# A change to a kernel

A Trainium2 kernel in raw Bass. Each change is traced through the code before it is run; then its result is given, and at the end why.

## The inputs

From the reference program:

~~~python
D_MODEL = 1024
BATCH = 1
SEQ = 256
DEPTH = 1
GRID_W = 64
CTX_LEN = 256
MLA_HEADS = 8
MLA_NOPE = 64
MLA_ROPE = 32
MLA_QK = MLA_NOPE + MLA_ROPE
MLA_V = 64
Q_LORA = 384
KV_LORA = 256
NA_HEADS = 8
NA_DIM = 64
NA_WIN_H = 8
NA_WIN_W = 16
MIX_WIDTH = MLA_HEADS * MLA_V + NA_HEADS * NA_DIM
Q_COLS = Q_LORA + NA_HEADS * NA_DIM
KV_COLS = KV_LORA + MLA_ROPE + 2 * NA_HEADS * NA_DIM
N_GROUPS = 4
EXPERTS_PER_GROUP = 4
N_EXPERTS = N_GROUPS * EXPERTS_PER_GROUP
TOP_K_IN_GROUP = 2
D_EXPERT = 512
Q_BLOCK = 128
ROPE_THETA = 10000.0
NORM_EPS = 1e-6
MASK_VALUE = -1e30
CHUNK = 64
D_MIX = D_MODEL
HEAD_DIM = 64
N_HEADS_A = 8
N_HEADS_B = 8
D_A = N_HEADS_A * HEAD_DIM
D_B = N_HEADS_B * HEAD_DIM
SG_BLOCK = 128
D_FF = 2816
CONV_W = 3
EPS = 1e-6
D_IN = 2 * D_A + 3 * D_B + N_HEADS_B
_drawn_inputs = setup_inputs
def setup_inputs(seed=0):
    out = dict(first_inputs(seed))
    for name, value in second_inputs(seed + 1).items():
        if name != "x":
            out[name + "_2"] = value
    return out
def setup_inputs(seed=0):
    import zlib
    import numpy as np
    out = dict(_drawn_inputs(seed))
    spreads = {}
    factors = {'b_mod': 2.728,
     'norm_attn_g': 8.0,
     'norm_ffn_g': 4.956,
     'q_a_norm_g': 8.0,
     'kv_a_norm_g': 8.0,
     'na_rel_bias': 4.467,
     'b_router_group': 8.0,
     'b_router_expert': 8.0,
     'norm_mix_g_2': 3.508,
     'sg_ln_g_2': 7.938,
     'norm_ffn_g_2': 11.191,
     'b_conv_2': 22.955,
     'norm_final_g_2': 21.554,
     'sg_b_2': 3.254}
    for name, (base, spread) in spreads.items():
        noise = np.random.default_rng([zlib.crc32(name.encode()), seed]).standard_normal(out[name].shape)
        drawn = base * np.exp(spread * noise) if base else spread * noise
        out[name] = __import__('jax').numpy.asarray(drawn.astype(out[name].dtype))
    for name, factor in factors.items():
        out[name] = (out[name] * factor).astype(out[name].dtype)
    return out
~~~

## The kernel

This version passes the check below. Parts that the changes do not touch are left out, as marked.

~~~python
from contextlib import ExitStack
import concourse.bass as bass
from concourse import mybir
P = 128
T = 256
D = 1024
KD = D // P
NT = T // P
H = 8
HD = 64
QK = 96
NOPE, ROPE = 64, 32
QL, KVL = 384, 256
# ... lines 14 to 18 left out
EPS = 1e-6
# ... lines 20 to 25 left out
SLOTS = 6
SLOT = 4096
# ... lines 28 to 34 stand in the diff
L_IN2 = L_MOE + 3 * NE
L_OUT2 = L_IN2 + 5
L_UP = L_OUT2 + 2
N_UP = NP // 2
L_DOWN = L_UP + N_UP
N_DOWN = (NP + 3) // 4
# ... lines 41 to 47 stand in the diff
        return (3, 4, 5, 2, 3,  4, 5)[n - L_IN2]
    if n < L_DOWN:
        return 2 + (n - L_UP) % 2
    return (4, 5, 3, 2, 4, 5)[n - L_DOWN]
def last_in_slot(n):
    before = [m for m in range(n) if slot_of(m) == slot_of(n)]
    return before[-1] if before else None
def landed_count(n):
    first = L_IN2 if n >= L_IN2 else 0
    return 16 * sum(1 for m in range(first, n + 1) if slot_of(m) == slot_of(n))
def columns(widths):
    at, out = 0, {}
    for name, w in widths:
        out[name] = at
        at += w
    return out, at
VEC, NVEC = columns([("c", 16), ("b_mod", 48), ("g_attn", 8), ("g_ffn", 8), ("g_qa", 3), ("g_kva", 2),
# ... lines 65 to 83 stand in the diff
BANK2 = [0, 1, 2, 3, 5, 4, 0, 1, 4, 5, 0, 6, 4, 5, 6, 7, 6, 7, 6, 7]
SG_BANK = (2, 3)
# ... lines 86 to 89 left out
def chunks(prod, loads, narrow):
    out = []
    for n, (kind, i, _e) in enumerate(prod):
        if kind in narrow:
            first, cols = narrow[kind]
            out.append((loads[kind], 0, KD, first + i * cols, cols, n))
        elif kind in loads and i == 0:
# ... lines 97 to 99 left out
CHUNK1 = chunks(PROD, {"ql": L_QL, "kvl": L_KVL, "naq": L_NAQ, "nak": L_NAK, "nav": L_NAV},
# ... lines 101 to 112 left out
def copied(prod, n):
    e = prod[n][2]
    return e, sum(1 for p in prod[:n + 1] if p[2] == e)
# ... lines 116 to 126 left out
def block_pair_kernel(nc, xT_d, ctxT_d, vec_d, row_d, con_d, w_mod, w_in, w_uq, w_ukv, bias_d, w_out,
                      wr_d, w_gate, w_up, w_down, w_in2, wf_d, sgw_d, w_out2, w_up2, w_down2, gfin_d, out_d):
    with ExitStack() as ctx:
        def sb(name, shape):
            return ctx.enter_context(nc.sbuf_tensor(name, shape, F32))
        def sem(name):
            return ctx.enter_context(nc.semaphore(name))
        banks = [ctx.enter_context(nc.psum_tensor(f"banks{i}", [P, 2, 512], F32)) for i in range(4)]
        bank = [banks[i // 2][:, i % 2, :] for i in range(8)]
        with ExitStack() as first:
            def sb_first(name, shape):
                return first.enter_context(nc.sbuf_tensor(name, shape, F32))
            ring = sb_first("ring", [P, SLOTS, SLOT])
# ... lines 140 to 142 left out
            arena = sb_first("arena", [P, 9216])
        with ExitStack() as early:
            def sb_early(name, shape):
                return early.enter_context(nc.sbuf_tensor(name, shape, F32R))
            sb_early("below_slot_2", [P, 2, SLOT])
            hT_lo = sb_early("hT_lo", [P, KD, 2 * T])
            sb_early("below_big", [P, 3 * SLOT + 2 * KD * T])
            hT_hi = sb_early("hT_hi", [P, KD, 2 * T])
        def sb_r(name, shape):
            return ctx.enter_context(nc.sbuf_tensor(name, shape, F32R))
# ... lines 153 to 160 left out
        xT = sb("xT", [P, KD, T])
        att = sb("att", [P, 4, 512])
        con = sb("con", [P, NCON])
# ... lines 164 to 166 left out
        rstd = sb("rstd", [P, 512])
# ... lines 168 to 172 left out
        mod = sb("mod", [P, 48, 2])
        A1 = sb("A1", [P, KD, 2])
# ... lines 175 to 183 left out
        ctxT = osb[:, :, :].rearrange("p a (b t) -> p (a b) t", t=T)
        hT = arena[:, 0:4096].rearrange("p (k t) -> p k t", t=2 * T)
# ... lines 186 to 193 left out
        modp = mixT[:, :, :].rearrange("p a t -> p (a t)")
# ... lines 195 to 205 left out
        naq = arena[:, 4096:5120].rearrange("p (i t) -> p i t", t=T)
        nak = arena[:, 5120:7168].rearrange("p (i t) -> p i t", t=2 * T)
        nav = arena[:, 7168:9216].rearrange("p (j n) -> p j n", n=512)
# ... lines 209 to 221 left out
        kr = mixT[:, 4:6, :].rearrange("p a t -> p (a t)")
# ... lines 223 to 227 left out
        ident = con[:, CON["ident"]:CON["ident"] + P]
        tri = con[:, CON["tri"]:CON["tri"] + P]
        upper = con[:, CON["upper"]:CON["upper"] + P]
        upper_ones = con[:, CON["upper"]:CON["upper"] + 2 * P]
        ones = con[:, CON["ones"]:CON["ones"] + P]
        namask = con[:, CON["namask"]:CON["namask"] + 64]
        same, turn, rot = (con[:, CON[name]:CON[name] + P] for name in ("same", "turn", "rot"))
        cos, sin = (con[:, CON[name]:CON[name] + T] for name in ("cos", "sin"))
# ... lines 236 to 242 stand in the diff
            return big[:, 3072 + 512 * (h % 2):3584 + 512 * (h % 2)].rearrange("p (j t) -> p j t", t=T)
        def chunk_src(chunk, c):
            load, k, nk, col, cols, _ = chunk[c]
            width = {L_QL: QL, L_KVL: 288}.get(load, 512)
            w = ring[:, slot_of(load), 0:KD * width].rearrange("p (k n) -> p k n", k=KD)
            return w[:, k:k + nk, col:col + cols]
        def chunk_part(part, chunk, c):
            _, _, nk, _, cols, _ = chunk[c]
# ... lines 251 to 256 left out
        def down_half_of(d, half):
            at = (2 * (d % 2) + half) * D
# ... lines 259 to 262 left out
        def v_(name, i, n=1):
            return vec[:, VEC[name] + i:VEC[name] + i + n]
# ... lines 265 to 267 left out
        mod_streamed, mod_copied, mod_picked = sem("mod_streamed"), sem("mod_copied"), sem("mod_picked")
        mod_first = sem("mod_first")
        in_x, in_ctx, in_vec, in_con, in_row = sem("in_x"), sem("in_ctx"), sem("in_vec"), sem("in_con"), sem("in_row")
# ... lines 271 to 277 stand in the diff
        normed = sem("normed")
        in_rest, inv2 = sem("in_rest"), sem("inv2")
        in_wf, f_part, f_copied = sem("in_wf"), sem("f_part"), sem("f_copied")
        spread, y_made = sem("spread"), sem("y_made")
        shifted, shifted_lo = sem("shifted"), sem("shifted_lo")
        chunk_hi, chunk_lo = [sem(f"chunk_hi{i}") for i in range(2)], [sem(f"chunk_lo{i}") for i in range(2)]
        strip_read = sem("strip_read")
        prod_ready, prod_a, prod_d = sem("prod_ready"), sem("prod_a"), sem("prod_d")
# ... lines 286 to 317 left out
                                                        sem("row_out"))
        out_done = sem("out_done")
# ... lines 320 to 327 stand in the diff
                return chunk_lo[0], max(c for c in range(len(CHUNK1)) if CHUNK1[c][0] == n) + 1
            if n < L_MOD2:
                return prod_ready, product(PROD, *{L_UQ: ("uq", 3), L_UKV: ("vm", 3)}[n])
# ... lines 331 to 334 left out
            if n < L_OUT2:
                return chunk_lo[1], max(c for c in range(len(CHUNK2)) if CHUNK2[c][0] == n) + 1
# ... lines 337 to 342 stand in the diff
        def yacc(m):
            return bank[4 + m // 2][:, (m % 2) * T:(m % 2 + 1) * T]
# ... lines 345 to 351 left out
        NORM_STEP, SUMMED, NORMED, SQUARED = [0, 2, 3, 4], [0, None, 2, 3], [0, None, 16, 24], [None, None, 0, 8]
        TAIL = 4
# ... lines 354 to 359 stand in the diff
            def issue(n, src, cols=SLOT):
# ... lines 361 to 379 stand in the diff
            issue(L_NAV, *w_in_part("nav"))
            issue(L_UQ, w_uq, 3 * 768)
            issue(L_UKV, w_ukv, 2 * 1024)
# ... lines 383 to 386 left out
            def expert_loads(i, before=None):
                for j in range(6):
                    n = L_MOE + j
                    if before is None:
                        sp.wait_ge(*((proj_out, KD) if slot_of(n) < 3 else through(last_in_slot(n))))
                    else:
                        sp.wait_ge(used, before + (j + 1))
                    src = (w_gate, w_up, w_down)[j // 2][i * 2 + j % 2]
                    sp.dma_start(ring[:, slot_of(n), :], src).then_inc(landed[slot_of(n)], 16)
# ... lines 396 to 398 left out
            sp.wait_ge(turns_ready, 1)
# ... lines 400 to 404 left out
            for n in range(5):
                if n < 4:
                    sp.wait_ge(used, more * 48 + (43, 44, 45, 48)[n])
# ... lines 408 to 412 left out
            with sp.Fori(0, (N_UP - 1) // 2 - 1) as i:
                for e in range(2):
                    sp.wait_ge(wide_lo, i * 8 + (4 * e + 4))
                    sp.dma_start(ring[:, slot_of(L_UP + e), :], w_up2[i * 2 + (2 + e)]
                                 ).then_inc(landed2[slot_of(L_UP + e)], 16)
# ... lines 418 to 421 left out
            for q in range(NT):
                for half in range(2):
                    cols = slice(half * 512, (half + 1) * 512)
                    sp.wait_ge(row_out, 2 * q + half + 1)
                    sp.dma_start(out_d[q * P:(q + 1) * P, cols], outtok[:, q, cols]).then_inc(out_done, 16)
# ... lines 427 to 432 stand in the diff
            pool.wait_ge(kr_done, 1)
            for h in range(4):
                nc.gpsimd.tensor_copy(kT[rope_rows(h), h:H:4, :],
                                      kr[rope_rows(h), :].unsqueeze(1).broadcast_to([32, 2, 512]))
# ... lines 437 to 459 left out
            pool.wait_ge(prod2_a, copied(PROD2, at2("nck", 3))[1])
# ... lines 461 to 466 left out
            pool.dma_start(g_row, gfin_d.broadcast_to([P, D])).then_inc(in_gfin, 16)
        @block.scalar
        def _(act):
            steps = [0]
            def link(ins):
                steps[0] += 1
                ins.then_inc(astep, 1)
                act.wait_ge(astep, steps[0])
            act.dma_start(vec[:, :], vec_d).then_inc(in_vec, 16)
            act.dma_start(con[:, 0:CON_FIRST], con_d[:, 0:CON_FIRST]).then_inc(in_con, 16)
            act.wait_ge(in_vec, 16)
            act.wait_ge(mod_first, 2)
# ... lines 479 to 508 stand in the diff
                act.wait_ge(prod_ready, n + 1)
                scale = 1.0
                if kind == "ql":
# ... lines 512 to 525 left out
                elif kind == "kn":
                    nc.scalar.activation(kT[nope_rows(0), 2 * i, :], src[nope_rows(0), :], ACT.Copy)
                    dst, src = kT[nope_rows(1), 2 * i + 1, :], src[nope_rows(1), :]
# ... lines 529 to 539 stand in the diff
                    nc.scalar.activation(rq, rq, ACT.Sqrt).then_inc(lat_std, 1)
                    nc.scalar.activation(rkv, rkv, ACT.Sqrt).then_inc(lat_std, 1)
                for c in chunks_after(CHUNK1, n):
# ... lines 543 to 557 left out
            def pair_copies(s):
                q = PAIRS[s][2]
                for e in range(2):
# ... lines 561 to 563 left out
                    nc.scalar.activation(ptT1[:, e, :, q * P:(q + 1) * P],
                                         bank[4 + e].rearrange("p (j t) -> p j t", t=P), ACT.Copy).then_inc(A["pt"], 1)
            for s in range(LAST + 2):
# ... lines 567 to 574 left out
                if s == 13:
                    act.wait_ge(mod_streamed, N_MOD)
                    nc.scalar.activation(modp2, bank[7], ACT.Copy).then_inc(mod_copied, 1)
# ... lines 578 to 604 left out
            def norm(r, updated, after):
                prefetch(ACT.Sqrt)
                for k in range(KD):
                    act.wait_ge(updated, k + 1)
                    nc.scalar.activation(sq[:, k, :], xT[:, k, :], ACT.Square).then_inc(squared, 1)
                    after(k)
                act.wait_ge(var, NORM_STEP[r] + 1)
                nc.scalar.activation(rs[:, 0:2], rs[:, 0:2], ACT.Sqrt).then_inc(std, 1)
# ... lines 613 to 734 left out
            def up_hi(j, half):
                nc.scalar.activation(granule(w_hi, j, half), up_half_of(j, half), ACT.Copy).then_inc(wide_hi, 1)
            def down_hi(d, half):
                if d % 2 == 0 and half == 0:
                    act.wait_ge(landed2[slot_of(L_DOWN + d // 2)], landed_count(L_DOWN + d // 2))
                nc.scalar.activation(w_hi[:, d % 2, half, :], down_half_of(d, half), ACT.Copy).then_inc(wide_hi, 1)
            def hidden_hi(at, b, n):
                act.wait_ge(hid_done, n)
                nc.scalar.activation(hid_hi[:, at, :], yconv[:, b, 1, :], ACT.Copy).then_inc(hid_hi_done, 1)
            def after_out2(m):
# ... lines 745 to 747 left out
                elif m < 6:
                    if m == 4:
                        act.wait_ge(landed2[slot_of(L_UP)], landed_count(L_UP))
                    up_hi(0, m - 4)
            norm(3, resid2, after_out2)
            for k in range(KD):
                act.wait_ge(normed, NORMED[3] + k + 1)
                nc.scalar.activation(h2_hi[:, k, :], h2[:, k, :], ACT.Copy).then_inc(h2_hi_done, 1)
            for half in range(2):
                up_hi(1, half)
            def pair(i, j, first=False, last=False):
# ... lines 759 to 771 left out
                for g in range(2):
                    at = i * 4 + (j + 22 * g)
                    nc.scalar.activation(yconv[:, b, g, :], bank[j % 4][:, g * T:(g + 1) * T], ACT.Identity,
                                         bias=vec[:, bass.ds(at + VEC["b_conv"], 1)],
                                         scale=vec[:, bass.ds(at + (VEC["w_conv"] + 88), 1)]).then_inc(conv0, 1)
# ... lines 777 to 791 left out
            for q in range(NT):
# ... lines 793 to 796 left out
                act.wait_ge(row_var, q + 1)
                nc.scalar.activation(rs[:, 4 + q:5 + q], rs[:, 4 + q:5 + q], ACT.Sqrt).then_inc(row_std, 1)
# ... lines 799 to 805 stand in the diff
                arrive(n)
                w = slot(n, KD)
                for k in range(KD):
                    g = 32 * (k % 4)
                    last = nc.tensor.matmul(bank[b][g:g + 32, :], cs[:, k, C_AT - row:C_AT - row + 32], w[:, k, :],
                                            start=(first and k < 4), stop=(final and k >= 4), skip_group_check=True)
                last.then_inc(mod_streamed, 1)
# ... lines 813 to 844 stand in the diff
                last.then_inc(lat_ss, 1)
                for k in range(2):
                    last = nc.tensor.matmul(bank[5][:, :], ones, attf[:, 768 + 512 * k:1280 + 512 * k],
# ... lines 848 to 860 stand in the diff
                                                start=(part is w_hi and x is x_hi and k == 0),
                                                stop=(x is x_lo and k == KD - 1))
                return last
# ... lines 864 to 875 left out
            def strip_product(stage, chunk, cs_, dst, x_hi, x_lo, release=None, ks=range(KD)):
                for k in ks:
                    c = cs_[k // 2]
                    if k % 2 == 0:
                        pe.wait_ge(chunk_hi[stage], c + 1)
                        pe.wait_ge(chunk_lo[stage], c + 1)
# ... lines 882 to 885 left out
                    last = nc.tensor.matmul(dst, x_lo[:, k, :], chunk_part(w_hi, chunk, c)[:, k % 2, :],
                                            start=False, stop=(k == KD - 1))
# ... lines 888 to 894 stand in the diff
                bank_free(PROD, n, prod_a, prod_d)
                dst = bank[n % 4]
                if kind in loads and i == 0:
                    arrive(loads[kind])
# ... lines 899 to 911 stand in the diff
                elif kind in ("uq", "ur"):
# ... lines 913 to 916 left out
                    at = (i if kind == "uq" else 4 + i) * P
# ... lines 918 to 925 left out
                elif kind == "vm":
                    w = ring[:, slot_of(L_UKV), 0:2048].rearrange("p (k n) -> p k n", k=2)
                    for k in range(2):
# ... lines 929 to 935 stand in the diff
                elif kind == "rotq":
                    pe.wait_ge(prod_a, copied(PROD, UQ_FIRST)[1])
                    pe.wait_ge(prod_d, copied(PROD, UQ_FIRST + 1)[1])
# ... lines 939 to 979 left out
            pe.wait_ge(prod_a, total(PROD, "A"))
            pe.wait_ge(prod_d, total(PROD, "D"))
# ... lines 982 to 1004 left out
            def pair_values(i):
# ... lines 1006 to 1009 left out
                for j in range(4):
                    for e in range(2):
                        last = nc.tensor.matmul(bank[6][HD * e:HD * (e + 1), 0:T],
                                                v[:, j, (2 * hp + e) * HD:(2 * hp + e + 1) * HD], ptT1[:, e, j, :],
                                                start=(j == 0), stop=(j == 3))
                last.then_inc(A["pv"], 1)
            def picks():
                pe.wait_ge(mod_copied, 5)
                for t in range(4):
                    last = nc.tensor.matmul(bank[7][:, 8 * t:8 * t + 8], modp2[:, t * P:(t + 1) * P], pick8,
                                            start=True, stop=True)
                last.then_inc(mod_picked, 1)
            def out_part(stage, chunk, c, m, ks):
                high, low = chunk_part(w_hi, chunk, c + m), chunk_part(w_lo, chunk, c + m)
# ... lines 1024 to 1029 left out
            def out_split(stage, c, m):
                pe.wait_ge(chunk_hi[stage], c + m + 1)
                pe.wait_ge(chunk_lo[stage], c + m + 1)
# ... lines 1033 to 1036 left out
            def turn_x(k):
                pe.wait_ge(resid, k + 1)
                for q in range(NT):
                    last = nc.tensor.matmul(xtok(q, k // 4)[:, (k % 4) * P:(k % 4 + 1) * P], xT[:, k, q * P:(q + 1) * P],
                                            ident, is_transpose=True, start=(k % 4 == 0), stop=(k % 4 == 3),
# ... lines 1042 to 1236 left out
            def product2(kind, i, parts=None):
# ... lines 1238 to 1241 left out
                done = True
# ... lines 1243 to 1247 left out
                elif kind in STRIPS2:
                    parts = range(4) if parts is None else parts
                    done = 3 in parts
# ... lines 1251 to 1253 left out
                elif kind in ("q", "k"):
                    parts = range(3) if parts is None else parts
                    done = 2 in parts
# ... lines 1257 to 1262 left out
                elif kind == "nck":
                    for j in range(2):
# ... lines 1265 to 1267 left out
                        last = nc.tensor.matmul(dst[:, j * T + P:(j + 1) * T], lf[:, 1, h:h + 1].broadcast_to([P, P]),
                                                upper, start=False, stop=True)
# ... lines 1270 to 1365 left out
            def seed(q, ks):
                for k in ks:
                    nc.tensor.matmul(ytok(q, k // 4)[:, (k % 4) * P:(k % 4 + 1) * P], xT[:, k, q * P:(q + 1) * P],
                                     ident, is_transpose=True, start=(k % 4 == 0), stop=False, skip_group_check=True)
# ... lines 1370 to 1433 left out
        def _(dve):
            steps = [0]
            def link(ins):
                steps[0] += 1
                ins.then_inc(vstep, 1)
                dve.wait_ge(vstep, steps[0])
            V = nc.vector
            def bc(ap, axis, shape):
                return ap.unsqueeze(axis).broadcast_to(shape)
            def low_part(dst, src, high):
                return V.tensor_tensor(dst, src, high.bitcast(F32), ALU.subtract)
            def chunk_to_lo(stage, chunk, c):
                dve.wait_ge(chunk_hi[stage], c + 1)
                low_part(chunk_part(w_lo, chunk, c), chunk_src(chunk, c), chunk_part(w_hi, chunk, c)
                         ).then_inc(chunk_lo[stage], 1)
# ... lines 1449 to 1451 left out
            dve.wait_ge(in_vec, 16)
            V.tensor_tensor(g_sq[:, :, 1], v_("g_final", 0, 8), v_("g_final", 0, 8), ALU.mult).then_inc(mod_first, 1)
            V.scalar_tensor_tensor(g_both[:, :], v_("g_final", 0, 8), D ** 0.5, v_("g_mix2", 0, 8), ALU.mult, ALU.mult
                                   ).then_inc(mod_first, 1)
            dve.wait_ge(sumsq, SUMMED[0] + 1)
# ... lines 1457 to 1491 stand in the diff
                dve.wait_ge(prod_ready, n + 1)
                if kind == "ql":
# ... lines 1494 to 1496 left out
                elif kind == "kr":
                    link(V.tensor_copy(tiny[:, 14:16], bank[4][:, T:T + 2]))
                    for half in range(2):
                        at = slice(half * T, (half + 1) * T)
# ... lines 1501 to 1514 left out
                    for e in range(2):
                        ins = V.tensor_copy(kT[nope_rows(e), 2 * i + e, :], src[nope_rows(e), :])
# ... lines 1517 to 1522 stand in the diff
                    ins = V.tensor_tensor(rtmp[:, 0, :], src[:, 0:T], sin, ALU.mult)
                elif kind == "rotq":
                    ins = V.tensor_tensor(rtmp, src[:, :].rearrange("p (r t) -> p r t", t=T), bc(sin, 1, [P, 2, T]), ALU.mult)
                ins.then_inc(prod_d, 1)
                if kind == "rotk":
                    dve.wait_ge(prod_d, copied(PROD, n)[1])
                    V.tensor_tensor(kr[:, 0:T], kr[:, 0:T], rtmp[:, 0, :], ALU.add).then_inc(kr_done, 1)
                if kind == "rotq":
                    link(V.tensor_tensor(qr, qr, bc(cos, 1, [P, 2, T]), ALU.mult))
                    dve.wait_ge(prod_d, copied(PROD, n)[1])
                    for h in range(4):
# ... lines 1534 to 1539 stand in the diff
                    V.tensor_scalar(rkv, bank[5][:, :], 1.0 / KVL, EPS, ALU.mult, ALU.add).then_inc(lat_var, 1)
# ... lines 1541 to 1547 stand in the diff
                    for k in range(2):
                        V.scalar_tensor_tensor(kvlat[:, k, :], kvlat[:, k, :], v_("g_kva", k), rkv, ALU.mult, ALU.mult
# ... lines 1550 to 1565 left out
            def pair_scale(s):
# ... lines 1567 to 1570 left out
                for e in range(2):
                    at = att[:, 2 * (s % 2) + e, :]
                    V.tensor_scalar(at, at, rinv[:, u + e:u + e + 1], None, ALU.mult).then_inc(A["scaled"], 1)
            def pair_outputs(i):
                dve.wait_ge(A["pv"], i + 1)
                high, src = mix_hi[0][:, i, :], bank[6][:, 0:T]
                link(V.tensor_copy(high, src))
                low_part(mix_lo[0][:, i, :], src, high).then_inc(A["out"], 1)
            def rest_of_mod():
                dve.wait_ge(mod_picked, 5)
                link(V.tensor_tensor(mod[:, 16:48, 0].rearrange("p (c t) -> p t c", t=4),
                                     bank[7][:, 0:32].rearrange("p (t c) -> p t c", t=4),
                                     v_("b_mod", 16, 32).rearrange("p (c t) -> p t c", t=4), ALU.add))
                link(V.scalar_tensor_tensor(A2[:, :], mod[:, 32:40, 0], 1.0, v_("g_ffn", 0, 8), ALU.add, ALU.mult))
            for s in range(LAST + 3):
# ... lines 1586 to 1630 left out
            V.tensor_tensor(wr_x, wr[:, :, :], bc(A2[:, :], 2, [P, KD, 32]), ALU.mult).then_inc(wr_scaled, 1)
# ... lines 1632 to 1638 left out
            def norm(r, gain, dst):
                dve.wait_ge(sumsq, SUMMED[r] + 1)
                link(V.tensor_scalar(rs[:, 0:2], bank[NORM_BANK[r]][:, 0:2], 1.0 / D, EPS, ALU.mult, ALU.add))
                V.reciprocal(rs[:, 0:2], rs[:, 0:2]).then_inc(var, 1)
# ... lines 1643 to 1650 left out
            V.tensor_scalar(rs[:, 4:6], rs[:, 4:6], 1.0 / D, EPS, ALU.mult, ALU.add).then_inc(var, 1)
# ... lines 1652 to 1818 left out
            for b in range(2):
                dve.wait_ge(sg_mm, b + 1)
                at = slice(4 * b * HD, 4 * (b + 1) * HD)
# ... lines 1822 to 1906 left out
            for q in range(NT):
# ... lines 1908 to 1913 left out
                for half in range(2):
                    cols = slice(half * 512, (half + 1) * 512)
                    V.scalar_tensor_tensor(outtok[:, q, cols], ytok(q, half)[:, :], rs[:, 4 + q:5 + q], g_row[:, cols],
                                           ALU.mult, ALU.mult).then_inc(row_out, 1)
def kernel(**inputs):
# ... lines 1919 to 1937 left out
    con = _np.zeros((P, NCON), _np.float32)
# ... lines 1939 to 1949 left out
    half = ROPE // 2
    inv = (_np.float32(10000.0) ** (-_np.arange(0, half, 2, dtype=_np.float32) / _np.float32(half))).astype(_np.float32)
    pos = _np.arange(T)
    ang = _np.concatenate([(pos // GRID_W).astype(_np.float32)[:, None] * inv,
                           (pos % GRID_W).astype(_np.float32)[:, None] * inv], axis=1).T
    con[:, CON["cos"]:CON["cos"] + T] = _np.tile(_np.cos(ang), (8, 1))
# ... lines 1956 to 1963 stand in the diff
    dr = k[None] // GRID_W - q[:, None] // GRID_W + 7
    dc = _np.clip(k[None] % GRID_W - q[:, None] % GRID_W + 15, 0, 30)
# ... lines 1966 to 1969 left out
    def by_expert(w):
        return w.reshape(NE, -1, P, w.shape[2]).transpose(0, 2, 1, 3).reshape(NE, P, SLOT)
    def by_rows(w):
# ... lines 1973 to 1979 stand in the diff
    w_uq, w_ukv = a["w_uq"][0], a["w_ukv"][0]
    rope_heads = sorted(range(H), key=lambda h: (h // 4, rope_group(h)))
    w_uq = _np.concatenate(columns_of(w_uq, range(H), 0, NOPE) + columns_of(w_uq, rope_heads, NOPE, ROPE), axis=1)
    w_ukv = _np.concatenate(columns_of(w_ukv, range(H), 0, NOPE) + columns_of(w_ukv, range(H), NOPE, HD), axis=1)
    feeds = {
# ... lines 1985 to 1988 left out
        "w_in2": by_columns(a["w_in_2"][0][:, 0:2560]), "wf": _np.concatenate([a["w_in_2"][0][:, 2560:], _np.zeros((D, 24), _np.float32)],
                                                           axis=1).reshape(KD, P, 32).transpose(1, 0, 2),
# ... lines 1991 to 2002 left out
~~~

## The check

Each version is built for the chip and then run in the instruction-level simulator with its race detector on. The run must end, and the outputs must be finite and agree with the reference within bounds. A version can fail by a data race, a semaphore race, a deadlock, NaN or inf, wrong values, a read of memory that it has not written, or a refusal by the build. The simulator fills memory that was never written with NaN and refuses most reads of bytes that still belong to an earlier tile. The race detector takes semaphore waits and drains, with what follows from them, as order. Queue order serves between TensorE's matmuls and transposes, except in the row-tile case below; on another engine it does not order a compute instruction's write after an earlier compute instruction's read, whatever the distance. It also counts as data races, when nothing orders them, two engines on one PSUM bank and 32-partition quadrant, reads included; two matmuls from different row tiles of one tiling mode into one bank and quadrant; and two Pool instructions in which different Q7 cores both read or both write the same 16 partitions, the cores being counted from each operand's start partition. A wait on an engine's compute instruction covers its earlier compute instructions. Most reads of SBUF or PSUM bytes last written under another tensor's name are refused, padding included.

## Change 1, to the kernel above

~~~diff
--- before.py
+++ after.py
@@ -28,7 +28,8 @@
 CAP = 64
 NPAIR = NE // 2
 N_MOD = 12
-L_QL, L_KVL, L_NAQ, L_NAK, L_NAV, L_UQ, L_UKV = range(4, 11)
+L_QL, L_MOD, L_NAQ, L_KVL, L_NAK, L_NAV, L_UQ, L_UKV = 0, 1, 5, 6, 7, 8, 9, 10
+MOD_ORDER = (0, 2, 1, 3)
 L_MOD2 = 11
 L_OUT = 19
 L_MOE = 21
@@ -41,7 +42,7 @@
 N_LOADS = L_DOWN + N_DOWN
 def slot_of(n):
     if n < L_MOE:
-        return (3, 4, 5, 2,  3, 4, 5, 3, 4, 5, 3,  4, 5, 3, 4, 5, 3, 4, 5,  3, 4)[n]
+        return (3,  4, 5, 2, 4,  5, 3, 4, 5, 3, 4,  5, 3, 4, 5, 3, 4, 5, 3,  4, 5)[n]
     if n < L_IN2:
         return (3, 4, 5, 0, 1, 2)[(n - L_MOE) % 6]
     if n < L_UP:
@@ -65,19 +66,19 @@
                      ("g_final", 8), ("g_mix2", 8), ("g_ffn2", 8), ("b_conv", 44), ("w_conv", 132),
                      ("sg_b", 8)])
 ROW, NROW = columns([("b_router", 20), ("f_bias", 8), ("sg_ln", 512)])
-CON, NCON = columns([("upper", 128), ("ones", 128), ("pick", 2), ("pick8", 8), ("pick20", 20), ("ident", 128), ("tri", 128),
+CON, NCON = columns([("upper", 128), ("ones", 128), ("pick4", 4), ("pick8", 8), ("pick20", 20), ("ident", 128), ("tri", 128),
                      ("namask", 64), ("same", 128), ("turn", 128), ("rot", 128), ("cos", T), ("sin", T), ("desc", 4),
                      ("iota", 64)])
 CON_FIRST = CON["ident"]
-PROD = ([("ql", i, "AD"[i % 2]) for i in range(3)] + [("kvl", 0, "D"), ("kvl", 1, "A"), ("kr", 0, "D")]
-        + [("naq", i, "AD"[i % 2]) for i in range(4)]
+PROD = ([("ql", i, "AD"[i % 2]) for i in range(3)] + [("naq", i, "AD"[i % 2]) for i in range(4)]
+        + [("kvl", 0, "D"), ("kvl", 1, "A"), ("kr", 0, "D")]
         + [("nak", i, "AD"[i % 2]) for i in range(4)] + [("krs", 0, "D"), ("rotk", 0, "D")]
         + [("nav", i, "AD"[i % 2]) for i in range(4)]
         + [("ur", 0, "A"), ("ur", 1, "D"), ("uq", 0, "A"), ("uq", 1, "D"), ("rotq", 0, "D"), ("uq", 2, "A"),
            ("uq", 3, "A"), ("kn", 0, "A"), ("kn", 1, "D"), ("kn", 2, "A"), ("kn", 3, "D")]
         + [("vm", i, "AD"[i % 2]) for i in range(4)])
-N_BEFORE_LAT = 10
-W_IN = {"ql": (0, QL), "kvl": (QL, 288), "naq": (QL + 288, 512), "nak": (QL + 800, 512), "nav": (QL + 1312, 512)}
+N_BEFORE_LAT = 12
+W_IN = {"ql": (0, QL), "naq": (QL, 512), "kvl": (QL + 512, 288), "nak": (QL + 800, 512), "nav": (QL + 1312, 512)}
 PROD2 = ([("va", i, "A") for i in range(2)] + [("u", i, "A") for i in range(2)] + [("q", 0, "A"), ("f", 0, "D"),
          ("k", 0, "A"), ("cq", 0, "D")] + [("nck", i, "A") for i in range(4)] + [("q", 1, "A"), ("k", 1, "A")]
          + [("v", i, "A") for i in range(2)] + [(kind, i, "A") for i in range(2, 4) for kind in ("q", "k")])
@@ -236,7 +237,7 @@
         iota = con[:, CON["iota"]:CON["iota"] + CAP]
         pick20 = con[:, CON["pick20"]:CON["pick20"] + 20]
         pick8 = con[:, CON["pick8"]:CON["pick8"] + 8]
-        pick = con[:, CON["pick"]:CON["pick"] + 2]
+        pick4 = con[:, CON["pick4"]:CON["pick4"] + 4]
         desc = con[:, CON["desc"]:CON["desc"] + 4]
         ptT1 = osb[:, :, :].rearrange("p e (j t) -> p e j t", t=T)
         def ptT(h):
@@ -271,7 +272,7 @@
         in_sg, in_bias = sem("in_sg"), sem("in_bias")
         silu_c = sem("silu_c")
         vstep, astep = sem("vstep"), sem("astep")
-        squares, squared = [sem("squares0")], sem("squared")
+        x_sq, ctx_sq, squared = sem("x_sq"), sem("ctx_sq"), sem("squared")
         sumsq = sem("sumsq")
         var = sem("var")
         std = sem("std")
@@ -320,8 +321,8 @@
         def through(n):
             def product(prod, kind, i):
                 return [p[:2] for p in prod].index((kind, i)) + 1
-            if n < 4:
-                return mod_streamed, n + 1
+            if L_MOD <= n < L_MOD + 4:
+                return mod_streamed, n - L_MOD + 1
             if n == L_KVL:
                 return prod_ready, product(PROD, "kr", 0)
             if n < L_UQ:
@@ -337,6 +338,8 @@
             if n < L_UP:
                 return chunk_lo[1], OUT2 + 4 * (n - L_OUT2 + 1)
             return wide_lo, 4 * (n - L_UP + 1)
+        def home(n):
+            return arena[:, 4096:8192] if n == L_MOD + 2 else ring[:, slot_of(n), :]
         block = ctx.enter_context(nc.Block())
         def xtok(q, half):
             return bank[4 + 2 * q + half]
@@ -354,6 +357,7 @@
         def ytok(q, half):
             return bank[4 + 2 * q + half]
         NAV_DONE = [p[:2] for p in PROD].index(("nav", 3)) + 1
+        KVL_FIRST = [p[:2] for p in PROD].index(("kvl", 0))
         UQ_FIRST = [p[:2] for p in PROD].index(("ur", 0))
         @block.sync
         def _(sp):
@@ -361,19 +365,19 @@
                 prev = last_in_slot(n)
                 if prev is not None and not L_MOE <= prev < L_IN2:
                     sp.wait_ge(*through(prev))
-                sp.dma_start(ring[:, slot_of(n), 0:cols], src).then_inc(
+                sp.dma_start(home(n)[:, 0:cols], src).then_inc(
                     (landed2 if n >= L_IN2 else landed)[slot_of(n)], 16)
             def w_in_part(name):
                 first, width = W_IN[name]
                 return w_in[:, KD * first:KD * (first + width)], KD * width
             sp.dma_start(xT[:, :, :], xT_d).then_inc(in_x, 16)
+            issue(L_QL, *w_in_part("ql"))
             for n in range(4):
-                issue(n, w_mod[n])
+                issue(L_MOD + n, w_mod[MOD_ORDER[n]])
             sp.dma_start(ctxT, ctxT_d).then_inc(in_ctx, 16)
-            issue(L_QL, *w_in_part("ql"))
+            issue(L_NAQ, *w_in_part("naq"))
             issue(L_KVL, *w_in_part("kvl"))
             sp.dma_start(con[:, CON_FIRST:NCON], con_d[:, CON_FIRST:NCON]).then_inc(in_rest, 16)
-            issue(L_NAQ, *w_in_part("naq"))
             sp.dma_start(row[:, :], row_d.broadcast_to([P, NROW])).then_inc(in_row, 16)
             sp.dma_start(wr[:, :, :], wr_d).then_inc(in_row, 16)
             issue(L_NAK, *w_in_part("nak"))
@@ -427,6 +431,10 @@
             sp.wait_ge(out_done, 16 * 2 * NT)
         @block.gpsimd
         def _(pool):
+            for n in (4, 2, 1):
+                pool.wait_ge(ctx_sq, {4: 1, 2: 2, 1: 3}[n])
+                nc.gpsimd.tensor_tensor(hT[:, 0:n, T:2 * T], hT[:, 0:n, T:2 * T], hT[:, n:2 * n, T:2 * T], ALU.add
+                                        ).then_inc(ctx_sq, 1)
             def rope_rows(h):
                 return slice(32 * rope_group(h), 32 * rope_group(h) + 32)
             pool.wait_ge(shifted_lo, 2 * KD)
@@ -479,30 +487,32 @@
             nc.scalar.activation(cs[:, :, C_AT:C_AT + 2], vec[:, 0:16].rearrange("p (k c) -> p k c", c=2), ACT.Silu
                                  ).then_inc(silu_c, 1)
             act.wait_ge(in_x, 16)
-            nc.scalar.activation(hT[:, :, 0:T], xT[:, :, :], ACT.Square).then_inc(squares[0], 1)
+            nc.scalar.activation(hT[:, :, 0:T], xT[:, :, :], ACT.Square).then_inc(x_sq, 1)
             act.wait_ge(var, NORM_STEP[0] + 1)
             nc.scalar.activation(rstd[:, 0:T], rstd[:, 0:T], ACT.Sqrt).then_inc(std, 1)
-            for half in range(4):
-                act.wait_ge(mod_streamed, half + 1)
-                nc.scalar.activation(modp[:, half * 512:(half + 1) * 512], bank[half][:, :], ACT.Copy
-                                     ).then_inc(mod_copied, 1)
             def chunk_to_hi(stage, chunk, c):
                 load = chunk[c][0]
                 if c == 0 or chunk[c - 1][0] != load:
                     act.wait_ge((landed2 if load >= L_IN2 else landed)[slot_of(load)], landed_count(load))
                 nc.scalar.activation(chunk_part(w_hi, chunk, c), chunk_src(chunk, c), ACT.Copy
                                      ).then_inc(chunk_hi[stage], 1)
-            for c in range(3):
-                chunk_to_hi(0, CHUNK1, c)
-            for s in range(2):
-                if s == 1:
-                    chunk_to_hi(0, CHUNK1, 3)
-                    act.wait_ge(var, NORM_STEP[0] + 2)
-                    nc.scalar.activation(rstd[:, T:2 * T], rstd[:, T:2 * T], ACT.Sqrt).then_inc(std, 1)
-                for k in range(KD):
+            def mod_copy(half):
+                act.wait_ge(mod_streamed, 2 * half + 2)
+                nc.scalar.activation(modp[:, half * 512:(half + 1) * 512], bank[4 + half], ACT.Copy).then_inc(mod_copied, 1)
+            def shift(s, ks):
+                for k in ks:
                     act.wait_ge(normed, NORMED[0] + KD * s + k + 1)
                     nc.scalar.activation(hT_hi[:, k, s * T:(s + 1) * T], hT[:, k, s * T:(s + 1) * T], ACT.Identity,
                                          bias=mod[:, k, s:s + 1]).then_inc(shifted, 1)
+            for c in range(3):
+                chunk_to_hi(0, CHUNK1, c)
+            mod_copy(0)
+            shift(0, range(4))
+            mod_copy(1)
+            act.wait_ge(in_ctx, 16)
+            nc.scalar.activation(hT[:, :, T:2 * T], ctxT, ACT.Square).then_inc(ctx_sq, 1)
+            shift(0, range(4, KD))
+            chunk_to_hi(0, CHUNK1, 3)
             def out_of_psum(n):
                 kind, i, e = PROD[n]
                 src = bank[n % 4]
@@ -529,11 +539,15 @@
                 elif kind == "vm":
                     dst, src = vm[:, i, :], src[:, :]
                 nc.scalar.activation(dst, src, ACT.Copy, scale=scale).then_inc(prod_a, 1)
-            done = 0
             for n, (kind, i, e) in enumerate(PROD):
-                if n == 5:
-                    act.wait_ge(prod_d, copied(PROD, 3)[1])
-                    act.wait_ge(prod_a, copied(PROD, 4)[1])
+                if n == 2:
+                    act.wait_ge(var, NORM_STEP[0] + 2)
+                    nc.scalar.activation(rstd[:, T:2 * T], rstd[:, T:2 * T], ACT.Sqrt).then_inc(std, 1)
+                if n == 3:
+                    shift(1, range(KD))
+                if n == KVL_FIRST + 2:
+                    act.wait_ge(prod_d, copied(PROD, KVL_FIRST)[1])
+                    act.wait_ge(prod_a, copied(PROD, KVL_FIRST + 1)[1])
                     nc.scalar.activation(attf[:, 0:1792], lat[:, :], ACT.Square).then_inc(lat_sq, 1)
                 if n == N_BEFORE_LAT:
                     act.wait_ge(lat_var, 2)
@@ -799,7 +813,7 @@
         @block.tensor
         def _(pe):
             def slot(n, k):
-                return ring[:, slot_of(n), 0:SLOT // k * k].rearrange("p (k n) -> p k n", k=k)
+                return home(n)[:, 0:SLOT // k * k].rearrange("p (k n) -> p k n", k=k)
             def arrive(n):
                 pe.wait_ge((landed2 if n >= L_IN2 else landed)[slot_of(n)], landed_count(n))
             def mod_stream(n, b, row=0, first=True, final=True):
@@ -813,32 +827,17 @@
             def mod_pick(half):
                 pe.wait_ge(mod_copied, half + 1)
                 for t in range(4):
-                    c = 8 * half + 2 * t
-                    last = nc.tensor.matmul(bank[6][:, c:c + 2], modp[:, (4 * half + t) * P:(4 * half + t + 1) * P], pick,
+                    at = 16 * half + 4 * t
+                    last = nc.tensor.matmul(bank[6][:, at:at + 4], modp[:, (4 * half + t) * P:(4 * half + t + 1) * P], pick4,
                                             start=True, stop=True)
                 last.then_inc(mod_picked, 1)
-            pe.wait_ge(silu_c, 1)
-            def square_sum(part):
-                pe.wait_ge(squares[0], part + 1)
-                at = slice(part * T, (part + 1) * T)
-                for k in range(KD):
-                    last = nc.tensor.matmul(bank[7][:, at], ones, hT[:, k, at], start=(k == 0), stop=(k == KD - 1))
-                last.then_inc(sumsq, 1)
-            for half in range(4):
-                mod_stream(half, half)
-                if half == 0:
-                    pe.wait_ge(in_con, 16)
-                    square_sum(0)
-                else:
-                    mod_pick(half - 1)
-            mod_pick(3)
-            square_sum(1)
             def bank_free(prod, n, sa, sd):
                 if n >= 4:
                     e, count = copied(prod, n - 4)
                     pe.wait_ge(sa if e == "A" else sd, count)
             def latent_sums():
                 pe.wait_ge(lat_sq, 1)
+                pe.wait_ge(prod_d, copied(PROD, KVL_FIRST + 2)[1])
                 for k in range(3):
                     last = nc.tensor.matmul(bank[4][:, 0:T], ones, attf[:, k * T:(k + 1) * T],
                                             start=(k == 0), stop=(k == 2))
@@ -848,13 +847,14 @@
                                             start=(k == 0), stop=(k == 1))
                 last.then_inc(lat_ss, 1)
             loads = {"ur": L_UQ, "kn": L_UKV, "vm": L_UKV}
-            def tile_product(stage, chunk, c, dst, x_hi, x_lo, hi_done, lo_done, passes=range(3)):
+            def tile_product(stage, chunk, c, dst, x_hi, x_lo, hi_done, lo_done, passes=range(3),
+                             ks=range(KD)):
                 pe.wait_ge(chunk_hi[stage], c + 1)
                 for n in passes:
                     part, x, done = ((w_hi, x_hi, hi_done), (w_lo, x_hi, None), (w_hi, x_lo, lo_done))[n]
                     if part is w_lo:
                         pe.wait_ge(chunk_lo[stage], c + 1)
-                    for k in range(KD):
+                    for k in ks:
                         if done is not None:
                             pe.wait_ge(done[0], done[1] + k + 1)
                         last = nc.tensor.matmul(dst, chunk_part(part, chunk, c)[:, k, :], x[:, k, :],
@@ -888,7 +888,28 @@
                     if release is not None and k % 2 == 1 and k < KD - 1:
                         last.then_inc(release, 1)
                 return last
+            def latent_q(n, ks):
+                return tile_product(0, CHUNK1, n, bank[n][:, 0:T], hT_hi[:, :, 0:T], hT_lo[:, :, 0:T],
+                                    (shifted, 0) if n == 0 else None, (shifted_lo, 0) if n == 0 else None, ks=ks)
+            pe.wait_ge(silu_c, 1)
+            pe.wait_ge(in_con, 16)
+            pe.wait_ge(x_sq, 1)
+            for k in range(KD):
+                last = nc.tensor.matmul(bank[7][:, 0:T], ones, hT[:, k, 0:T], start=(k == 0), stop=(k == KD - 1))
+            last.then_inc(sumsq, 1)
+            mod_stream(L_MOD, 4, 0, True, False)
+            mod_stream(L_MOD + 1, 4, 2, False, True)
+            mod_pick(0)
+            latent_q(0, range(4))
+            mod_stream(L_MOD + 2, 5, 0, True, False)
+            latent_q(1, range(4))
+            latent_q(2, range(4))
+            mod_stream(L_MOD + 3, 5, 2, False, True)
+            mod_pick(1)
             for n, (kind, i, _e) in enumerate(PROD):
+                if n == 3:
+                    pe.wait_ge(ctx_sq, 4)
+                    nc.tensor.matmul(bank[7][:, T:2 * T], ones, hT[:, 0, T:2 * T], start=True, stop=True).then_inc(sumsq, 1)
                 if n == N_BEFORE_LAT:
                     pe.wait_ge(in_rest, 16)
                     latent_sums()
@@ -899,13 +920,14 @@
                 if kind == "kr":
                     arrive(L_KVL)
                     last = rope_keys(dst, bank[4][:, T:T + 2])
-                elif kind in ("ql", "kvl", "naq", "nak"):
+                elif kind == "ql":
+                    last = latent_q(n, range(4, KD))
+                elif kind in ("kvl", "naq", "nak"):
                     c = chunks_of(CHUNK1, n)[0]
-                    cols = T if kind in ("ql", "naq") else 2 * T
-                    first = {0: 0, 3: KD}.get(n)
+                    cols = T if kind == "naq" else 2 * T
+                    first = n == KVL_FIRST
                     last = tile_product(0, CHUNK1, c, dst[:, 0:cols], hT_hi[:, :, 0:cols], hT_lo[:, :, 0:cols],
-                                        None if first is None else (shifted, first),
-                                        None if first is None else (shifted_lo, first))
+                                        (shifted, KD) if first else None, (shifted_lo, KD) if first else None)
                 elif kind == "nav":
                     last = strip_product(0, CHUNK1, chunks_of(CHUNK1, NAV_DONE - 1), dst[:, :],
                                          hT_hi[:, :, i * P:(i + 1) * P], hT_lo[:, :, i * P:(i + 1) * P])
@@ -929,7 +951,7 @@
                         last = nc.tensor.matmul(dst[:, :], kvlat[:, k, i * P:(i + 1) * P], w[:, k, 512:1024],
                                                 start=(k == 0), stop=(k == 1))
                 elif kind == "krs":
-                    pe.wait_ge(prod_d, copied(PROD, 5)[1])
+                    pe.wait_ge(prod_d, copied(PROD, KVL_FIRST + 2)[1])
                     last = nc.tensor.matmul(dst[:, :], same, kr_parts, start=True, stop=True)
                 elif kind == "rotk":
                     last = nc.tensor.matmul(dst[:, 0:T], turn, kr_parts[:, 0:T], start=True, stop=True)
@@ -1457,35 +1479,33 @@
             V.tensor_scalar(rstd[:, 0:T], bank[7][:, 0:T], 1.0 / D, EPS, ALU.mult, ALU.add).then_inc(var, 1)
             dve.wait_ge(std, NORM_STEP[0] + 1)
             link(V.reciprocal(rstd[:, 0:T], rstd[:, 0:T]))
-            dve.wait_ge(in_ctx, 16)
-            V.tensor_tensor(hT[:, :, T:2 * T], ctxT, ctxT, ALU.mult).then_inc(squares[0], 1)
-            dve.wait_ge(mod_picked, 4)
-            dve.wait_ge(in_vec, 16)
-            link(V.tensor_tensor(mod[:, 0:16, :], bank[6][:, 0:32].rearrange("p (n c) -> p n c", c=2),
-                                 bc(v_("b_mod", 0, 16), 2, [P, 16, 2]), ALU.add))
-            link(V.scalar_tensor_tensor(A1[:, :, :], mod[:, 8:16, :], 1.0, bc(v_("g_attn", 0, 8), 2, [P, 8, 2]),
-                                        ALU.add, ALU.mult))
-            for s in range(2):
-                if s == 1:
-                    dve.wait_ge(sumsq, SUMMED[0] + 2)
-                    V.tensor_scalar(rstd[:, T:2 * T], bank[7][:, T:2 * T], 1.0 / D, EPS, ALU.mult, ALU.add
-                                    ).then_inc(var, 1)
-                    chunk_to_lo(0, CHUNK1, 3)
-                    dve.wait_ge(std, NORM_STEP[0] + 2)
-                    link(V.reciprocal(rstd[:, T:2 * T], rstd[:, T:2 * T]))
-                for k in range(KD):
-                    src = (xT, ctxT)[s][:, k, :]
-                    V.scalar_tensor_tensor(hT[:, k, s * T:(s + 1) * T], src, A1[:, k, s:s + 1],
+            for c in range(3):
+                chunk_to_lo(0, CHUNK1, c)
+            def modulation(half):
+                def block(t):
+                    return t.rearrange("p (i u) c -> p i u c", i=2)[:, :, 4 * half:4 * half + 4, :]
+                dve.wait_ge(mod_picked, half + 1)
+                link(V.tensor_tensor(block(mod[:, 0:16, :]),
+                                     bank[6][:, 16 * half:16 * half + 16].rearrange("p (t i c) -> p i t c", t=4, i=2),
+                                     block(bc(v_("b_mod", 0, 16), 2, [P, 16, 2])), ALU.add))
+                ks = slice(4 * half, 4 * half + 4)
+                link(V.scalar_tensor_tensor(A1[:, ks, :], mod[:, 8 + 4 * half:12 + 4 * half, :], 1.0,
+                                            bc(v_("g_attn", 4 * half, 4), 2, [P, 4, 2]), ALU.add, ALU.mult))
+            def scaled_by_norm(s, ks):
+                for k in ks:
+                    V.scalar_tensor_tensor(hT[:, k, s * T:(s + 1) * T], (xT, ctxT)[s][:, k, :], A1[:, k, s:s + 1],
                                            rstd[:, s * T:(s + 1) * T], ALU.mult, ALU.mult).then_inc(normed, 1)
-                if s == 0:
-                    for c in range(3):
-                        chunk_to_lo(0, CHUNK1, c)
-                for k in range(KD):
+            def shifted_low(s, ks):
+                for k in ks:
                     dve.wait_ge(shifted, KD * s + k + 1)
                     V.scalar_tensor_tensor(hT_lo[:, k, s * T:(s + 1) * T], hT[:, k, s * T:(s + 1) * T],
                                            mod[:, k, s:s + 1], hT_hi[:, k, s * T:(s + 1) * T].bitcast(F32),
                                            ALU.add, ALU.subtract).then_inc(shifted_lo, 1)
-            dve.wait_ge(in_rest, 16)
+            for half in range(2):
+                modulation(half)
+                scaled_by_norm(0, range(4 * half, 4 * half + 4))
+                shifted_low(0, range(4 * half, 4 * half + 4))
+            chunk_to_lo(0, CHUNK1, 3)
             def out_of_psum(n):
                 kind, i, e = PROD[n]
                 src = bank[n % 4]
@@ -1517,6 +1537,7 @@
                 elif kind == "vm":
                     ins = V.tensor_copy(vm[:, i, :], src[:, :])
                 elif kind == "krs":
+                    dve.wait_ge(in_rest, 16)
                     V.tensor_tensor(kr[:, 0:T], src[:, 0:T], cos, ALU.mult)
                     ins = V.tensor_copy(kr[:, T:2 * T], src[:, T:2 * T])
                 elif kind == "rotk":
@@ -1534,6 +1555,16 @@
                         rows = slice(32 * rope_group(h), 32 * rope_group(h) + 32)
                         V.tensor_tensor(qT[rows, h:H:4, :], qr[rows], rtmp[rows], ALU.add)
             for n, (kind, i, e) in enumerate(PROD):
+                if n == 2:
+                    dve.wait_ge(sumsq, SUMMED[0] + 2)
+                    V.tensor_scalar(rstd[:, T:2 * T], bank[7][:, T:2 * T], 1.0 / D, EPS, ALU.mult, ALU.add
+                                    ).then_inc(var, 1)
+                if n == 3:
+                    dve.wait_ge(std, NORM_STEP[0] + 2)
+                    link(V.reciprocal(rstd[:, T:2 * T], rstd[:, T:2 * T]))
+                    scaled_by_norm(1, range(KD))
+                if n == 4:
+                    shifted_low(1, range(KD))
                 if n == N_BEFORE_LAT:
                     dve.wait_ge(lat_ss, 2)
                     V.tensor_scalar(rq, bank[4][:, 0:T], 1.0 / QL, EPS, ALU.mult, ALU.add).then_inc(lat_var, 1)
@@ -1541,7 +1572,7 @@
                     dve.wait_ge(lat_std, 2)
                     link(V.reciprocal(rq, rq))
                     link(V.reciprocal(rkv, rkv))
-                    dve.wait_ge(prod_a, copied(PROD, 4)[1])
+                    dve.wait_ge(prod_a, copied(PROD, KVL_FIRST + 1)[1])
                     for k in range(3):
                         V.scalar_tensor_tensor(qlat[:, k, :], qlat[:, k, :], v_("g_qa", k), rq, ALU.mult, ALU.mult
                                                ).then_inc(lat_done, 1)
@@ -1956,8 +1987,7 @@
     con[:, CON["sin"]:CON["sin"] + T] = _np.tile(_np.sin(ang), (8, 1))
     con[:, CON["desc"]:CON["desc"] + 4] = [4.0, 3.0, 2.0, 1.0]
     con[:, CON["iota"]:CON["iota"] + CAP] = 1 + _np.arange(CAP)
-    con[:, CON["pick"]] = i[:, 0] % 32 == 0
-    con[:, CON["pick"] + 1] = i[:, 0] % 32 == 1
+    con[:, CON["pick4"]:CON["pick4"] + 4] = i % 32 == _np.arange(4)
     con[:, CON["pick8"]:CON["pick8"] + 8] = i % 32 == 2 * _np.arange(8)
     con[:, CON["pick20"]:CON["pick20"] + 20] = i % 32 == _np.arange(20)
     q, k = _np.arange(T), _np.arange(T)
@@ -1973,7 +2003,7 @@
         return w.reshape(-1, P, w.shape[1]).transpose(1, 0, 2).reshape(P, -1)
     w_in = a["w_in"][0]
     w_in = _np.concatenate([by_rows(w_in[:, at:at + width]) for at, width in
-                            ((0, QL), (896, 288), (384, 512), (1184, 512), (1696, 512))], axis=1)
+                            ((0, QL), (384, 512), (896, 288), (1184, 512), (1696, 512))], axis=1)
     w_up2 = a["w_up_2"][0].reshape(KD, P, 2, N_UP, 2 * P).transpose(3, 1, 0, 2, 4).reshape(N_UP, P, SLOT)
     def columns_of(w, heads, first, n):
         return [w[:, h * (w.shape[1] // H) + first:h * (w.shape[1] // H) + first + n] for h in heads]
~~~

### Trace

1. The hunks in order.
 - Load numbers: L_QL=0, L_MOD=1..4, L_NAQ=5, L_KVL=6, L_NAK=7, L_NAV=8, L_UQ=9, L_UKV=10; `slot_of` table redrawn.
 - CON: "pick"(2) becomes "pick4"(4). PROD order: naq before kvl. N_BEFORE_LAT 12; W_IN reordered.
 - Semaphores `squares` split into x_sq and ctx_sq; `through` and `home` changed; load L_MOD+2 lives in arena[4096:8192].
 - Pool gains a tree add over hT[:, :, T:2T].
 - ScalarE: mod_copy from banks 4 and 5, ctx square, shift split in halves.
 - TensorE: mod_pick with four columns in bank 6, latent_q in two k halves, ctx sum in bank 7.
 - VectorE: modulation by halves, the s=1 work placed at n=2,3,4 of PROD.
 - Host: pick4 constants and w_in column order.

2. Slots. The new table gives 0:3, 1:4, 2:5, 3:2, 4:4, 5:5, 6:3, 7:4, 8:5, 9:3, 10:4, 11:5. Load 3 (L_MOD+2) has home arena but counts on landed[2]; slot 2 of the ring is not written. Its landed_count(3) is 16, the only slot 2 load before L_MOE. The MoE loads count landed[2] further, and `landed_count` counts load 3, as it formerly counted old load 3. Consistent. The early hT_lo sits after "below_slot_2" of 2 slots, so it overlays ring slot 2 (KD*512=4096 columns, exactly one slot). hT_lo written by `shifted_low` therefore no longer meets a mod load; that explains the arena home.

3. Is arena[4096:8192] free then? It holds naq 4096:5120, nak 5120:7168, nav 7168:9216. First write of naq is the copy of PROD n=3 by ScalarE, after prod_ready 4. TensorE read load 3 in `mod_stream(L_MOD + 2, 5, ...)` before product 3, so prod_ready on a later matmul covers it. hT_hi offset: 3*SLOT past the low part, then 2*KD*T=4096: begins at 2+1+3+1=7 slots, if big follows ring; it is `below_big`, so whether big lies over arena turns on left-out declarations. hT is arena[0:4096], disjoint from the load. The read under arena's name matches the DMA's name.

4. Waits in `issue`. Load 4 (slot 4): prev=1, through(1)=mod_streamed 1. Load 5 (slot 5): prev=2, mod_streamed 2. Load 6 (slot 3): prev=0, L_QL: falls past the L_MOD and L_KVL tests to n<L_UQ, `chunk_lo[0], max(c with load 0)+1` = 3. Load 7 slot 4: prev=4, mod_streamed 4. Load 8 slot 5: prev 5, chunk_lo for naq = 7. Load 9 slot 3: prev 6, prod_ready of kr. Load 10 slot 4: prev 7 nak. chunk_lo 3 means all ql chunks read by VectorE; VectorE's low waits chunk_hi, so ScalarE is done with slot 3 too. Could SP cycle? Load 4 waits on mod_streamed 1, which needs loads 0..1 only. ctxT is issued after load 4; load 4 waits only on the first stream. No cycle.
   L_MOD2 loads 11 onward: load 11 is slot 5 with prev 8 (nav), chunk_lo; 12 slot 3 prev 9, 13 slot 4 prev 10. These follow `through`'s existing clauses; the final two, 19 and 20, use slots 4 and 5. MoE load 21 has slot 3: prev is 18; `expert_loads` applies `proj_out, KD` for slots below 3 and through otherwise. It covers MoE loads of slots 3,4,5 with last 18,19,20. Load 24 on slot 0 waits on proj_out.

5. Chunk indices. CHUNK1 is enumerated over PROD, so the order becomes ql(3), naq, kvl, nak, nav. chunk_hi c=3 is now naq's first. `chunk_to_hi(0, CHUNK1, 3)` waits on landed[5], landed_count(5)=32 (loads 2, 5). w_hi capacity per chunk is in left-out lines; the formerly fourth chunk likewise was 3. The later releases use `chunks_after(CHUNK1, n)` (left out). Does w_lo chunk 3 overwrite something in use? With three ql chunks plus one already up in the old code, the same four places fill.

6. Modulation numbers. Stream MOD_ORDER (0,2,1,3): w_mod[0] shift columns 0:512 go to rows 0 and 1 of each 32 group, w_mod[2] scale columns to rows 2,3 through `row=2`. The slice is C_AT-row : +32, so column row+c holds c. `start=(first and k<4)`: first stream starts each of the four quadrants, second accumulates; other rows add zeros. Bank 4 rows 0..3 mean (shift c0, c1, scale c0, c1). pick4 sums partitions i%32==j over four quadrants: `i % 32 == arange(4)`, with i of shape (P,1) as the neighbouring pick8 line uses it. Result columns at=16*half+4*t: (i, c). VectorE views 16 columns as "(t i c)" t=4,i=2,c=2, permuted to p i t c; destination mod[:,0:16,:] as i,u,c with u 4*half..+4. mod index i*8+4*half+t. For half 0, w_mod[0] is columns 0:512, chunks 0..3; w_mod[2] is 1024:1536, chunks 8..11. Right. The grouping of non-adjacent output dims is stepped but free-dim only, four-dim operands; bc gives unsqueezed broadcast c with step 0, and rearrange splits i,u which is splittable. A1[:,ks] uses mod[8+4h:12+4h]. Right.

7. Bank 6 between engines: `mod_pick(1)` writes bank 6 while VectorE may read its columns 0:16 in modulation(0). Does anything order them? TensorE order before mod_pick(1): pe waits mod_copied 2, from mod_copy(1), which ScalarE issues after `shift(0, range(4))`, which waits normed ≥1..4. normed increments follow VectorE's linked modulation(0), whose read of bank 6 is complete by vstep. So mod_pick(1) comes after. The reverse, modulation(1), waits mod_picked 2. This suspicion ends there.

8. Banks 4, 5 and 7. mod_stream(.,5) and mod_copy(0) on bank 4 are different banks. Bank 4's next writer is PROD kr (`bank[4][:, T:T+2]`), behind much; mod_copy(0) ended before mod_pick(0). Bank 5 is read by mod_copy(1), then mod_pick(1) waits for it. Bank 7: x sum to columns 0:T; VectorE reads after sumsq 1; ctx sum writes T:2T at n=3 after ctx_sq 4. The VectorE read of bank 7[0:T] precedes var 1, ScalarE waits var 1 before the ctx square, which Pool and then TensorE follow. Ordered. rstd sqrt for T:2T waits var 2.

9. latent_q opens groups: bank n gets k 0..3 with the body's start conditioned on `part is w_hi and x is x_hi and k == 0`; stop on k==KD-1 in the last pass. First call, ks 0..3: starts at k=0, no stop; second call ks 4..7 has no start, accumulates. Bank 0, 1, 2 stay distinct, and between are streams to bank 5 and picks to bank 6. The first half of latent_q(1) waits chunk_hi 2, chunk_lo 2. VectorE runs chunk_to_lo 0..2 before modulation. ScalarE chunk_to_hi 0..2 comes before mod_copy(0). No circular wait: TensorE's first two mod streams precede.

10. Pool tree: ctx_sq. ScalarE square gives 1; Pool waits 1, adds n=4 →2; waits 2, n=2 →3; waits 3, n=1 →4. TensorE waits 4 and uses hT[:,0,T:2T]. Pool outputs are SBUF, F32, in place on the left half, right half disjoint. The ctx square writes hT[:, :, T:2T], and `scaled_by_norm(1)` overwrites those after std 2, var 2, sumsq 2, thus after TensorE's read and Pool's adds. Does the race detector order it? std←var←sumsq, chain complete.

11. Order across PROD for deadlock. VectorE at n=2 waits sumsq 2, but TensorE's ctx matmul is issued at n==3, after product 2. VectorE owns n=1 (D); n=2 is A. TensorE product 2 requires latent_q(2) and bank_free only for n≥4. So sumsq 2 arrives without VectorE n=2 work. ScalarE at n=2 waits var 2 before copying product 2: var 2 comes from VectorE after sumsq 2. Product 3 (naq) on TensorE needs chunk 3 hi and lo, issued before. Then ScalarE at n=3 runs shift(1), waiting normed 9..16; VectorE at n=3 waits std 2, scales. PROD n=3 is naq 0, A? "AD"[0]=A, so ScalarE copies n=3 after shift; VectorE n=4 runs shifted_low after shifted, then copies n=4. TensorE product 4 needs bank_free(0): ScalarE ql 0 copy, done earlier. Products 5, 6 need chunks from `chunks_after`, placed at n's copies. kvl (n=7) waits shifted 8+k+1. Progress.

12. Arena against naq copies: the copies of n=3 to 6 write 4096:5120, and step 3 covers them. Latent: ScalarE squares at n=KVL_FIRST+2=9 after prod_d copied(7) and prod_a copied(8); lat written by then, ql products earlier. latent_sums at n=12 (after kr n=9, nak 0,1) writes bank 4 [0:T]; the added wait `prod_d copied(9)` orders the VectorE read of bank 4's T:T+2. Is that read covered? The link'd copy precedes kr's prod_d increment. TensorE at N_BEFORE_LAT comes after nak 1 (n=11), and ScalarE/VectorE wait lat_var/lat_ss at n=12 after copying n≤11; lat_sq was issued at n=9. No cycle.

13. att as attf target 0:1792 and modp (mixT) versus kr and lat: modp now spans 1024 columns, kr = mixT[:,4:6], first columns 1024 if rows are T wide; kr is written at krs, long after the picks. Bytes of hT_lo's ring slot 2 carry a different name: hT_lo is F32R and written before read. Constants: pick4 lies before "ident", so CON_FIRST grows by 2 and the first con DMA covers it; TensorE waits in_con 16. `in_rest` moved to krs on VectorE, where cos first appears; rotq comes later.

14. VectorE dropped `dve.wait_ge(in_ctx, 16)`. scaled_by_norm(1) reads ctxT; sumsq 2 descends from ScalarE's square after in_ctx, so the landing is known transitively. The in_vec wait removed is still present at VectorE's start. Pool's shifted_lo 2*KD wait comes after the tree, and the tree needs only ScalarE, so nothing blocks.

15. Forecast. No fault survives on the printed lines. The riskiest new access is the mod load in arena[4096:8192] against naq's copy and whatever else overlays it; TensorE order before prod_ready 4 closes the printed part. Left-out overlays of w_hi chunk places and `chunks_after` keep some doubt.

Verdict before the run: it passes the check (chance of passing: 72 in 100).

### Result

The version deadlocked.

~~~text
DeadlockException: Deadlock detected!
simulate(): machine quiescent with 27 timeline(s) still parked — deadlock:
  The program has branches, so an instruction said to be still to come may never run.
  Core 0: PE is stuck at I-2388 (Matmult, kernel.py:1041): mod_copied (Sem112) 
~~~

## Trying a fix

The message, cut after `mod_copied`, parks TensorE at line 1041. That is the `modp2` matmul in `picks`: 1019 in the old numbering plus the 22 lines by which the diff has shifted there. It stands behind `pe.wait_ge(mod_copied, 5)`. The old kernel made five counts: four copies in `for half in range(4)` and one at `s == 13`. The change keeps only `mod_copy(0)` and `mod_copy(1)`, so with the copy at `s == 13` the printed total is three. `mod_picked` has the same slip: two calls of `mod_pick` and one of `picks` give three, but `rest_of_mod` waits for five. Both waits must ask for three. Extra increments would only pad the count. `mod_streamed` needs nothing: four streams remain at the front.

~~~diff
--- before.py
+++ after.py
@@ -1037,5 +1037,5 @@
                 last.then_inc(A["pv"], 1)
             def picks():
-                pe.wait_ge(mod_copied, 5)
+                pe.wait_ge(mod_copied, 3)
                 for t in range(4):
                     last = nc.tensor.matmul(bank[7][:, 8 * t:8 * t + 8], modp2[:, t * P:(t + 1) * P], pick8,
@@ -1609,5 +1609,5 @@
                 low_part(mix_lo[0][:, i, :], src, high).then_inc(A["out"], 1)
             def rest_of_mod():
-                dve.wait_ge(mod_picked, 5)
+                dve.wait_ge(mod_picked, 3)
                 link(V.tensor_tensor(mod[:, 16:48, 0].rearrange("p (c t) -> p t c", t=4),
                                      bank[7][:, 0:32].rearrange("p (t c) -> p t c", t=4),
~~~

The third `mod_copied` comes only from the copy of bank 7 into `modp2`, and the third `mod_picked` only from the last matmul of `picks`, so both waits can be met and still order the data. No memory or instruction is added. The remaining risk is a fault later in the kernel that the deadlock hid, perhaps in left-out lines that still count by the old order. It weighs little, since the first products have already run. Chance of passing: 88 in 100.

The patched version passed the check.

The run confirms the cause and both new counts; the patched version was not run on a chip. The patch cures the fault: each wait can now be met, and still covers the increment that marks its data ready. It gives up no overlap and no part of the change, and adds no order. The second hunk was not tested alone; its need rests on the count of the printed lines.

## Why change 1 failed

The rule is arithmetic: a wait for at least a count passes only if the increments that can come before it add up to that count. It comes from the code and from the simulator's report of a deadlock. Before the change four copies and four calls of `mod_pick` came ahead of the last copy and of `picks`, so the absolute waits for five were right. A chip would hang too: the Trainium skill's page on debugging hangs lists an unsatisfiable set of semaphore waits as a usual cause.

The trace in hindsight. No step visited `picks()` or `rest_of_mod()`. Steps 7 and 8 followed `mod_copied` and the picks only around `mod_copy`, `mod_pick` and `modulation`; the later waits, outside the diff, were not checked. Step 1 listed copies from two banks, but no step totalled the increments.

Step 11 claimed progress only for the first products, and step 15's "No fault survives on the printed lines" was false.

Step 4 reads the `proj_out, KD` line rightly, but the `through` clauses it relies on for loads 11 to 20 are partly left out, so that order was not shown there.

To carry over. When a change alters how many times a semaphore is raised, total its increments and compare them with every absolute wait on it in the whole kernel, including lines the diff does not touch.
